# A change to a kernel

A Trainium2 kernel in Tile. Each change is traced through the code before it is run; then its result is given, and at the end why.

## The inputs

From the reference program:

~~~python
D_MODEL = 1024
BATCH = 1
SEQ = 1024
DEPTH = 1
SSD_D_INNER = 1024
SSD_HEAD_DIM = 64
SSD_HEADS = SSD_D_INNER // SSD_HEAD_DIM
SSD_GROUPS = 2
SSD_D_STATE = 128
SSD_CONV = 4
SSD_CHUNK = 128
SSD_CONV_DIM = SSD_D_INNER + 2 * SSD_GROUPS * SSD_D_STATE
SSD_NORM_EPS = 1e-5
DA_HEADS = 8
DA_HEAD_DIM = 64
DA_WIDTH = DA_HEADS * 2 * DA_HEAD_DIM
ROPE_THETA = 500000.0
ROPE_DIM = DA_HEAD_DIM // 4
Q_BLOCK = 128
SUBLN_EPS = 1e-5
D_FF = 2816
FFN_CONV = 3
N_BRANCH = 2
NORM_EPS = 1e-6
IN_SPLITS = (
    SSD_D_INNER,
    SSD_D_INNER + SSD_CONV_DIM,
    SSD_D_INNER + SSD_CONV_DIM + SSD_HEADS,
    SSD_D_INNER + SSD_CONV_DIM + SSD_HEADS + DA_WIDTH,
    SSD_D_INNER + SSD_CONV_DIM + SSD_HEADS + 2 * DA_WIDTH,
    SSD_D_INNER + SSD_CONV_DIM + SSD_HEADS + 3 * DA_WIDTH,
)
IN_WIDTH = SSD_D_INNER + SSD_CONV_DIM + SSD_HEADS + 3 * DA_WIDTH + N_BRANCH * D_MODEL
kernel_name = 'hybrid_ssd_diffattn_gated_convffn'
~~~

The reference program's inputs, by name, type and shape:

~~~text
x: float32 [1, 1024, 1024]
c: float32 [1, 1024]
w_ada: float32 [1, 1024, 6144]
b_ada: float32 [1, 6144]
pre_norm1_w: float32 [1, 1024]
w_in: float32 [1, 1024, 7696]
conv_ssd_w: float32 [1, 4, 1536]
conv_ssd_b: float32 [1, 1536]
dt_bias: float32 [1, 16]
a_log: float32 [1, 16]
d_skip: float32 [1, 16]
ssd_norm_w: float32 [1, 1024]
w_ssd_o: float32 [1, 1024, 1024]
lambda_q1: float32 [1, 64]
lambda_k1: float32 [1, 64]
lambda_q2: float32 [1, 64]
lambda_k2: float32 [1, 64]
subln_w: float32 [1, 128]
w_attn_o: float32 [1, 1024, 1024]
w_out: float32 [1, 1024, 1024]
post_norm1_w: float32 [1, 1024]
pre_norm2_w: float32 [1, 1024]
w_up: float32 [1, 1024, 5632]
conv_ffn_w: float32 [1, 3, 5632]
conv_ffn_b: float32 [1, 5632]
w_down: float32 [1, 2816, 1024]
post_norm2_w: float32 [1, 1024]
~~~

## The kernel

This version passes the check below. Parts that the changes do not touch are left out, as marked.

~~~python
import math
from collections import deque
from contextlib import ExitStack
import numpy as np
import concourse.bass as bass
import concourse.tile as tile
from concourse import mybir
from concourse._compat import with_exitstack
F32 = mybir.dt.float32
F32R = mybir.dt.float32r
AF = mybir.ActivationFunctionType
ALU = mybir.AluOpType
AX = mybir.AxisListType
P = 128
D = 1024
S = 1024
HALF = 512
KD = D // P
NH = 16
NFF = 22
# ... lines 21 to 23 left out
V_B1S, V_B1C, V_PN1, V_CW, V_CB, V_SN, V_SUB, V_FW, V_FB = 0, 8, 16, 24, 72, 84, 92, 93, 225
NVEC = 269
R_DTB, R_AL, R_DS, R_LAM = 0, 16, 32, 48
NROW = 48 + 256
class Slots:
    def __init__(self, pool, n):
        self.pool = pool
        self.free_list = list(range(n))
        self.of = {}
    def get(self, name, dtype=F32, shape=(P, D)):
        k = self.free_list.pop(0)
# ... lines 35 to 40 stand in the diff
    def put(self, *tiles):
        for t in tiles:
            k, _ = self.of.pop(id(t))
            self.free_list.append(k)
@with_exitstack
def kernel_body(ctx: ExitStack, tc: tile.TileContext, a: dict, out: bass.AP, dbg=None):
    nc = tc.nc
    V, A, G, T, SP = nc.vector, nc.scalar, nc.gpsimd, nc.tensor, nc.sync
    cp = ctx.enter_context(tc.tile_pool(name="cp", bufs=1))
    wp = ctx.enter_context(tc.tile_pool(name="wp", bufs=1))
    sp = ctx.enter_context(tc.tile_pool(name="sp", bufs=1))
    pp = ctx.enter_context(tc.tile_pool(name="pp", bufs=1, space=bass.MemoryType.PSUM))
    dp = ctx.enter_context(tc.tile_pool(name="dp", bufs=1, space=bass.MemoryType.DRAM))
    SL = Slots(sp, NSLOT)
    def const(name, shape, dtype=F32):
        return cp.tile(shape, dtype, tag=name, name=name)
    def ps_mm(name):
        return pp.tile([P, 2, HALF], F32, tag="mm", name=name, bufs=2)
    def ps_wa(name):
        return pp.tile([P, HALF], F32, tag="wa", name=name, bufs=2)
    def ps_wb(name):
        return pp.tile([P, HALF], F32, tag="wb", name=name, bufs=1)
    def ps_wc(name):
        return pp.tile([P, HALF], F32, tag="wc", name=name, bufs=1)
    def split(hi, lo, raw):
        A.activation(hi, raw, AF.Copy)
        V.tensor_tensor(lo, raw, hi.bitcast(F32), op=ALU.subtract)
    def load_block(ap, name):
        raw = wp.tile([P, KD, P], F32, tag="wraw", name=f"{name}_raw", bufs=3)
        SP.dma_start(raw.rearrange("p k c -> p (k c)"), ap)
        hi = wp.tile([P, KD, P], F32R, tag="whi", name=f"{name}_hi", bufs=4)
        lo = wp.tile([P, KD, P], F32R, tag="wlo", name=f"{name}_lo", bufs=4)
        split(hi, lo, raw)
        return hi, lo
    def load_moving(src, k0, nk, c0, w, name):
        raw = wp.tile([P, nk, w], F32, tag="wraw", name=f"{name}_raw", bufs=3)
        SP.dma_start(raw, src[k0 * P : (k0 + nk) * P, c0 : c0 + w].rearrange("(k p) c -> p k c", p=P))
        hi = wp.tile([P, nk, w], F32R, tag="whi", name=f"{name}_hi", bufs=4)
        lo = wp.tile([P, nk, w], F32R, tag="wlo", name=f"{name}_lo", bufs=4)
        split(hi, lo, raw)
        return hi, lo
    def mm3(ps, pairs):
        n = len(pairs)
        for i, ((lh, ll), (rh, rl)) in enumerate(pairs):
            T.matmul(ps, lh, rh, start=(i == 0), stop=False)
            T.matmul(ps, lh, rl, start=False, stop=False)
            T.matmul(ps, ll, rh, start=False, stop=(i == n - 1))
    def block_half(ps, w, x, half):
        mm3(ps, [((w[0][:, k, :], w[1][:, k, :]), (x[k][half][:, 0, :], x[k][half][:, 1, :])) for k in range(KD)])
    def new_hl(name):
        return SL.get(name, F32R, (P, 2, HALF))
# ... lines 92 to 96 left out
    ident = const("ident", [P, P])
    SP.dma_start(ident, a["ident"])
    vec = const("vec", [P, NVEC])
# ... lines 100 to 102 left out
    nhalf = const("nhalf", [P, 8])
    V.memset(nhalf, -0.5)
    def rstd_of(dst, ss, mean_scale, eps):
        V.tensor_scalar(dst, ss, mean_scale, eps, op0=ALU.mult, op1=ALU.add)
        G.tensor_tensor(dst, dst, nhalf[:, : dst.shape[-1]], op=ALU.pow)
# ... lines 108 to 127 left out
        A.activation(junk, xts[i], AF.Square, accum_out=ss1[:, i : i + 1])
# ... lines 129 to 179 left out
        ps = (ps_wb, ps_wc)[n_h % 2](f"xtr{k}_{half}")
# ... lines 181 to 185 left out
        A.activation(xh, ps, AF.Identity, scale=a1[:, k : k + 1], bias=sh1[:, k : k + 1])
# ... lines 187 to 189 left out
    raw0 = [wp.tile([P, KD, P], F32, tag="wraw", name=f"wf{b}_raw", bufs=3) for b in range(3)]
# ... lines 191 to 201 left out
    EN = mybir.EngineType
    with tc.manual_schedule(engines={EN.PE, EN.DVE, EN.Activation, EN.SP}):
# ... lines 204 to 218 left out
        low = make_h(0, 0)
        V.tensor_copy(w0[0][0], raw0[0])
        V.tensor_tensor(w0[0][1], raw0[0], w0[0][0].bitcast(F32), op=ALU.subtract)
# ... lines 222 to 233 left out
        sums = [(j, k) for j in range(2, KD) for k in range(KD)]
        units = [(1, 0), (0, 1), (1, 1)] + [(k, h) for k in range(2, KD) for h in range(2)]
# ... lines 236 to 273 left out
    sel = const("sel_r", [P, NH], F32R)
    V.tensor_copy(sel, selr)
    zd = [dp.tile([P, D], F32, tag=f"zd{i}", name=f"zd{i}") for i in range(8)]
    vd = [dp.tile([P, D], F32, tag=f"vd{i}", name=f"vd{i}") for i in range(8)]
    yd = [dp.tile([P, D], F32, tag=f"yd{i}", name=f"yd{i}") for i in range(8)]
    gsd = [dp.tile([P, S], F32, tag=f"gsd{j}", name=f"gsd{j}") for j in range(8)]
    gad = [dp.tile([P, S], F32, tag=f"gad{j}", name=f"gad{j}") for j in range(8)]
    msd = [dp.tile([P, S], F32, tag=f"msd{j}", name=f"msd{j}") for j in range(8)]
# ... lines 282 to 288 stand in the diff
    kld = [dp.tile([64, S], F32, tag=f"kld{m}", name=f"kld{m}") for m in range(NH)]
    rowd = [dp.tile([1, D], F32, tag=f"rowd{i}", name=f"rowd{i}") for i in range(4)]
    def gate_out(ps, half, dst):
        e = vev[:, half, :]
        A.activation(e, ps, AF.Tanh, scale=0.5)
        SP.dma_start(dst[:, half * HALF : (half + 1) * HALF], e)
    for half in range(2):
# ... lines 296 to 298 left out
        for half in range(2):
# ... lines 300 to 305 left out
    nrow = SL.get("nrow")
    def ada_load(u):
        r, k = divmod(u, KD)
        SP.dma_start(adas[u % 4], a["w_ada"][k * P : (k + 1) * P, (r + 2) * D : (r + 3) * D])
    def ada_sum(u):
        r, k = divmod(u, KD)
        acc = accr[r % 2]
        if k == 0:
            V.tensor_scalar(acc, adas[u % 4], scl[:, 0:1], None, op0=ALU.mult)
        else:
# ... lines 316 to 332 stand in the diff
    def down_sums(k):
        for i in range(2):
            r0 = (k + KF * i) * P
            G.dma_start(wdr[i].rearrange("p h c -> p (h c)"), a["w_down"][r0 : r0 + P, :])
        (b11, b12), (b21, b22) = [(t[:, 0, :], t[:, 1, :]) for t in wdr]
        t1, t2, t3, t4 = wds[0][:, 0, :], wds[0][:, 1, :], wds[1][:, 0, :], wds[1][:, 1, :]
        G.tensor_tensor(t1, b12, b11, op=ALU.subtract)
        G.tensor_tensor(t2, b22, t1, op=ALU.subtract)
        G.tensor_tensor(t3, b22, b12, op=ALU.subtract)
        G.tensor_tensor(t4, b21, t2, op=ALU.subtract)
        for i in range(2):
            G.dma_start(wtd[("12", "34")[i]][:, k, :, :], wds[i])
# ... lines 345 to 347 left out
    with tc.manual_schedule(engines={EN.PE}):
        for b in range(12):
# ... lines 350 to 353 left out
            else:
                w = load_block(a["w_xbc"][b], f"wx{b}")
                ps = ps_mm(f"xbc{b}")
# ... lines 357 to 360 left out
            cw = vec[:, V_CW + 4 * b : V_CW + 4 * b + 4]
            A.activation(u, pf, AF.Identity, scale=cw[:, 3:4], bias=vec[:, V_CB + b : V_CB + b + 1])
            for d in (1, 2, 3):
                V.scalar_tensor_tensor(u[:, d:], pf[:, : S - d], cw[:, 3 - d : 4 - d], u[:, d:], op0=ALU.mult, op1=ALU.add)
# ... lines 365 to 372 stand in the diff
                    rows_done += 1
                for _ in range(4 if b in (5, 9) else 3):
                    ada_sum(n_ada)
# ... lines 376 to 389 left out
    dtr, dt, la, acum, ea, cd, dte, sp0_ = (sm1[:, n] for n in range(8))
    acx = sm2[:, 0:256].rearrange("p (c h) -> p c h", c=8)
    sp1_ = sm2[:, 256:384]
# ... lines 393 to 405 stand in the diff
            mm3(ps, [((hT[k][half][:, 0, tsl], hT[k][half][:, 1, tsl]), (wz[k // 2][0][:, k % 2, :], wz[k // 2][1][:, k % 2, :])) for k in range(KD)])
            lo = 0
            if c0 == 0:
                lo = NH
                V.tensor_tensor(dtr[:, i, :], ps[:, :NH], rows[:, R_DTB : R_DTB + NH], op=ALU.add)
            e = ev[n_ev % 2]
            n_ev += 1
            n = wdt - lo
            A.activation(e[:, 0, :n], ps[:, lo:], AF.Tanh, scale=0.5)
# ... lines 415 to 422 left out
    t1 = sp1_
# ... lines 424 to 426 left out
    V.tensor_scalar(t1, t0, 2.0, None, op0=ALU.add)
    V.reciprocal(t1, t1)
    V.tensor_tensor(t0, t0, t1, op=ALU.mult)
    V.tensor_tensor(t1, t0, t0, op=ALU.mult)
# ... lines 431 to 433 left out
        V.tensor_tensor(dtf, dtf, t1, op=ALU.mult)
        V.tensor_scalar(dtf, dtf, 2.0 / m, None, op0=ALU.add)
    V.tensor_tensor(dtf, dtf, t0, op=ALU.mult)
    V.scalar_tensor_tensor(dtf, x_, 0.0, dtf, op0=ALU.max, op1=ALU.add)
# ... lines 438 to 453 left out
    for half in range(2):
# ... lines 455 to 478 left out
    def run_bg(n):
        for _ in range(min(n, len(bg))):
            tag, f_ = bg.popleft()
            f_()
            finished.add(tag)
    def need(tag):
        while tag not in finished:
# ... lines 486 to 488 left out
        raw = wp.tile([P, 2, HALF], F32, tag="wraw", name=f"wv{vh}_{kp}_raw", bufs=3)
# ... lines 490 to 492 left out
        hi = wp.tile([P, 2, HALF], F32R, tag="whi", name=f"wv{vh}_{kp}_hi", bufs=4)
        lo = wp.tile([P, 2, HALF], F32R, tag="wlo", name=f"wv{vh}_{kp}_lo", bufs=4)
        wv[vh, kp] = hi, lo
        def high(k):
            return lambda: A.activation(hi[:, k], raw[:, k], AF.Copy)
        def low(k):
            return lambda: V.tensor_tensor(lo[:, k], raw[:, k], hi[:, k].bitcast(F32), op=ALU.subtract)
# ... lines 500 to 526 left out
    for kp in range(4):
# ... lines 528 to 530 left out
    def fill(n):
        for _ in range(n):
            next(stream, None)
# ... lines 534 to 542 left out
        pm = ps_mm(f"px{c}_{g}")
# ... lines 544 to 557 left out
        pm = ps_mm(f"pb{c}_{g}")
# ... lines 559 to 579 left out
        py = ps_wb(f"py{c}_{g}")
# ... lines 581 to 624 left out
    with tc.manual_schedule(engines={mybir.EngineType.PE, mybir.EngineType.DVE, mybir.EngineType.Activation}):
# ... lines 626 to 656 left out
        ps = ps_mm(f"gs{j}")
        for half in range(2):
            block_half(ps[:, half, :], w, hT, half)
        for half in range(2):
# ... lines 661 to 682 left out
        for dst, src in ((khi_, khd), (klo_, kld)):
# ... lines 684 to 693 left out
        ps = ps_wa(f"ytr{k}_{half}")
# ... lines 695 to 705 left out
    thl = [[SL.get(f"th{n}{i}", F32R) for n in ("hi", "lo")] for i in range(2)]
# ... lines 707 to 714 left out
        ps = ps_mm(f"{kind}p{b}")
        for half in range(2):
# ... lines 717 to 735 left out
    qst, kst, klo = [[[SL.get(f"{n}0_{s}", F32R) for s in range(2)]] for n in ("qst", "kst", "klo")]
# ... lines 737 to 740 left out
    with tc.manual_schedule(engines={EN.SP, EN.PE}):
# ... lines 742 to 765 left out
    V.reduce_sum(lams, lamt, axis=AX.X)
# ... lines 767 to 771 left out
    vt = [SL.get(f"vt{i}", F32, (P, 8, P)) for i in range(2)]
    for t, n in ((qst, "qst"), (kst, "kst"), (klo, "klo")):
        t.append([SL.get(f"{n}1_{s}", F32R) for s in range(2)])
    thl = [[SL.get(f"tq{n}{i}", F32R) for n in ("hi", "lo")] for i in range(2)]
    pt_ = [[SL.get(f"p{b}_{s}") for s in range(2)] for b in range(2)]
    aTs = [SL.get(f"aT{i}", F32, (P, 2, 4, P)) for i in range(1)]
    osb = SL.get("osb", F32, (P, 2, 4, P))
    gev = SL.get("gev", F32, (P, 2, HALF))
# ... lines 780 to 793 left out
            raws[n] = wp.tile([P, KD, P], F32, tag="wraw", name=f"{kind}{j}_raw", bufs=3)
# ... lines 795 to 799 left out
        raw = raws.pop(n)
        hi = wp.tile([P, KD, P], F32R, tag="whi", name=f"{kind}{j}_hi", bufs=4)
        lo = wp.tile([P, KD, P], F32R, tag="wlo", name=f"{kind}{j}_lo", bufs=4)
        splits[n] = hi, lo
        def part(k0):
            return lambda: V.tensor_tensor(lo[:, k0 : k0 + 4], raw[:, k0 : k0 + 4], hi[:, k0 : k0 + 4].bitcast(F32), op=ALU.subtract)
        def high(k0):
            return lambda: A.activation(hi[:, k0 : k0 + 4], raw[:, k0 : k0 + 4], AF.Copy)
# ... lines 808 to 854 left out
    def fill(n):
        for _ in range(n):
            next(stream, None)
# ... lines 858 to 862 left out
        L, bq, tsl = (i + 1) * P, i % 2, slice(i * P, (i + 1) * P)
        pr = pt_[bq]
# ... lines 865 to 894 left out
        pr = pt_[bq]
# ... lines 896 to 905 left out
    def transposes(t, k0):
        j, i = items[t]
        nk = min(4, i + 1 - k0)
# ... lines 909 to 924 left out
    def norm_o(j, grp):
        po, r0 = po_of[j, grp], rsm[:, grp, :, 0]
        A.copy(ob, po)
        def first():
# ... lines 929 to 934 left out
        def second():
            V.tensor_tensor(sqt, sqt, r0, op=ALU.mult)
            V.tensor_tensor(ob, ob, sqt[:, :, None].broadcast_to([P, 4, P]), op=ALU.mult)
        bg.extendleft([(("norm", j, grp), second), (None, lambda: None), (None, first), (None, lambda: None), (None, squares)])
    def out_o(j, grp):
        need(("norm", j, grp))
        ptr = ps_wb(f"ot{j}_{grp}")
        for qi in range(4):
            T.transpose(ptr[:, qi * P : (qi + 1) * P], ob[:, qi, :], ident)
        A.activation(oe, ptr, AF.Copy, scale=subw)
# ... lines 945 to 951 stand in the diff
        for _ in range(NFIRST - 6):
            fill(1)
            run_bg(2)
        probs(0, scores(0), 0)
        fill(6)
        pend = None
        for t, (j, i) in enumerate(items):
            quota = (j * sum(share) + sum(share[: i + 1])) * nfill // (8 * sum(share)) - done
# ... lines 960 to 982 left out
            fill(quota - f1 - f2)
            run_bg(1)
            emitted["values"] += 1
            if j < 7 and i == (4 if j == 0 else 3):
                load_heads(j + 1)
            if i % 4 == 3:
                norm_o(j, i // 4)
# ... lines 990 to 1001 stand in the diff
        for j in range(8):
            SP.dma_start(dbg["att"][j], atd[j])
# ... lines 1004 to 1022 stand in the diff
        for half in range(2):
            block_half(ps[:, half, :], w, oT, half)
        for half in range(2):
            hsl = slice(half * HALF, (half + 1) * HALF)
# ... lines 1027 to 1205 stand in the diff
        s1, s2, s3, s4 = gsum[0][:, 0, :], gsum[0][:, 1, :], gsum[1][:, 0, :], gsum[1][:, 1, :]
        G.tensor_tensor(s1, l21, l22, op=ALU.add)
# ... lines 1208 to 1215 stand in the diff
    KP = (KF + 1) // 2
    gst = [SL.get(f"gst{i}", F32, (P, 2, HALF)) for i in range(2)]
    gop = [[[SL.get(f"g{b}_{kp}_{n}", F32R, (P, 2, HALF)) for n in ("hi", "lo")] for kp in range(KP)] for b in range(2)]
    g2r = SL.get("g2r")
# ... lines 1220 to 1222 left out
    ssf = const("ssf", [P, 8, 2])
    rsf = const("rsf", [P, 8])
    SP.dma_start(g2r, rowd[3].broadcast_to([P, D]))
    bX = [ps_wa("dx0"), ps_wa("dx1"), ps_wb("dx2"), ps_wc("dx3")]
    mmx = [ps_mm(f"dy{i}") for i in range(2)]
    bY = [mmx[i // 2][:, i % 2, :] for i in range(4)]
    downs = (("a11", "b11", bX), ("a12", "b21", bY), ("s2", "t2", bX), ("s1", "t1", bY), ("s3", "t3", bX), ("s4", "b22", bY), ("a22", "t4", bX))
    n_st = 0
    def left_part(p, kp):
        nonlocal n_st
        if p >= len(downs):
            return
        nk = min(2, KF - 2 * kp)
# ... lines 1236 to 1242 stand in the diff
        nk = min(2, KF - 2 * kp)
        if n[0] == "b":
            r, c = int(n[1]) - 1, int(n[2]) - 1
            return load_moving(a["w_down"], r * KF + 2 * kp, nk, c * HALF, HALF, f"wd{n}_{kp}")
        raw = wp.tile([P, 2, HALF], F32, tag="wraw", name=f"wd{n}_{kp}_raw", bufs=3)
        i = int(n[1]) - 1
        SP.dma_start(raw[:, :nk], wtd[("12", "34")[i // 2]][:, 2 * kp : 2 * kp + nk, i % 2, :])
        hi = wp.tile([P, 2, HALF], F32R, tag="whi", name=f"wd{n}_{kp}_hi", bufs=4)
        lo = wp.tile([P, 2, HALF], F32R, tag="wlo", name=f"wd{n}_{kp}_lo", bufs=4)
        split(hi[:, :nk], lo[:, :nk], raw[:, :nk])
        return hi, lo
    def finish(i, ch, src, junk):
        csl = slice(ch * HALF, (ch + 1) * HALF)
        o = fo[i][:, csl]
        A.activation(junk, src, AF.Square, accum_out=ssf[:, i, ch : ch + 1])
        V.tensor_tensor(o, src, g2r[:, csl], op=ALU.mult)
    def write_out(i):
        r_ = rsf[:, i : i + 1]
# ... lines 1261 to 1265 left out
    for kp in range(KP):
        left_part(0, kp)
    for p, (ln, rn, bank) in enumerate(downs):
        wd = {}
        more = rn in ("t2", "t3", "t4", "b22")
# ... lines 1271 to 1273 left out
        for kp, q in sched:
# ... lines 1275 to 1277 left out
            tsl = slice(q * P, (q + 1) * P)
            gh, gl = gop[p % 2][kp]
            for kk in range(min(2, KF - 2 * kp)):
                k = 2 * kp + kk
                wh, wl = wd[kp][0][:, kk, :], wd[kp][1][:, kk, :]
# ... lines 1283 to 1315 left out
    b_ada = f("b_ada")
    taps = lambda w: w.reshape(w.shape[0], -1, 128).transpose(2, 1, 0).reshape(128, -1)
    vec = np.concatenate(
        [cols(b_ada[:1024]), cols(b_ada[1024:2048]), cols(f("pre_norm1_w")), taps(f("conv_ssd_w")), cols(f("conv_ssd_b")),
         cols(f("ssd_norm_w")), cols(f("subln_w")), taps(f("conv_ffn_w")), cols(f("conv_ffn_b"))], axis=1)
    rows = np.concatenate([f("dt_bias"), f("a_log"), f("d_skip"), f("lambda_q1"), f("lambda_k1"), f("lambda_q2"), f("lambda_k2")])[None]
    norms = np.stack([f("post_norm1_w"), f("pre_norm2_w"), f("pre_norm2_w"), f("post_norm2_w")])
# ... lines 1323 to 1365 left out
~~~

## The check

Each version is built for the chip and then run in the instruction-level simulator with its race detector on. The run must end, and the outputs must be finite and agree with the reference within bounds. A version can fail by a data race, a semaphore race, a deadlock, NaN or inf, wrong values, a read of memory that it has not written, or a refusal by the build. The simulator fills memory that was never written with NaN and refuses most reads of bytes that still belong to an earlier tile. Tile gives a tile its slot at its first write; tiles of one tag take their slots in the order in which the code first writes them, while other ready work may be reordered; a deadlock over slots is found when the kernel is built. The race detector takes semaphore waits and drains, with what follows from them, as order. Queue order serves between TensorE's matmuls and transposes, except in the row-tile case below; on another engine it does not order a compute instruction's write after an earlier compute instruction's read, whatever the distance. It also counts as data races, when nothing orders them, two engines on one PSUM bank and 32-partition quadrant, reads included; two matmuls from different row tiles of one tiling mode into one bank and quadrant; and two Pool instructions in which different Q7 cores both read or both write the same 16 partitions, the cores being counted from each operand's start partition. A wait on an engine's compute instruction covers its earlier compute instructions. Most reads of SBUF or PSUM bytes last written under another tensor's name are refused, padding included.

## Change 1, to the kernel above

~~~diff
--- before.py
+++ after.py
@@ -35,6 +35,9 @@
         t = self.pool.tile(list(shape), dtype, tag=f"s{k}", name=name, bufs=1)
         self.of[id(t)] = (k, t)
         return t
+    def take(self, old, *args):
+        self.put(old)
+        return self.get_last(*args)
     def get_last(self, *args):
         self.free_list.insert(0, self.free_list.pop())
         return self.get(*args)
@@ -282,7 +285,8 @@
     atd = [dp.tile([P, S], F32, tag=f"atd{j}", name=f"atd{j}") for j in range(8)]
     x1d = [dp.tile([P, D], F32, tag=f"x1d{i}", name=f"x1d{i}") for i in range(8)]
     KF = NFF // 2
-    gld = {n: dp.tile([P, KF, HALF], F32, tag=f"gld_{n}", name=f"gld_{n}") for n in ("a11", "a12", "a22", "s1", "s2", "s3", "s4")}
+    gld = {n: dp.tile([P, KF, HALF], F32, tag=f"gld_{n}", name=f"gld_{n}") for n in ("a11", "a12", "a22")}
+    gld |= {n: dp.tile([P, KF, 2, HALF], F32, tag=f"gld_{n}", name=f"gld_{n}") for n in ("s12", "s34")}
     wtd = {n: dp.tile([P, KF, 2, HALF], F32, tag=f"wtd_{n}", name=f"wtd_{n}") for n in ("12", "34")}
     qd = [dp.tile([P, S], F32, tag=f"qd{m}", name=f"qd{m}") for m in range(NH)]
     khd = [dp.tile([64, S], F32, tag=f"khd{m}", name=f"khd{m}") for m in range(NH)]
@@ -316,17 +320,20 @@
             V.scalar_tensor_tensor(acc, adas[u % 4], scl[:, k : k + 1], acc, op0=ALU.mult, op1=ALU.add)
     def ada_row(r):
         g, acc = r + 2, accr[r % 2]
-        SP.dma_start(brow, a["b_ada"][0:1, g * D : (g + 1) * D].broadcast_to([P, D]))
+        br, nr = brow[0:1, :], nrow[0:1, :]
+        SP.dma_start(br, a["b_ada"][0:1, g * D : (g + 1) * D])
         if g != 3:
-            SP.dma_start(nrow, a["norms"][r : r + 1, :].broadcast_to([P, D]))
+            SP.dma_start(nr, a["norms"][r : r + 1, :])
         for half in range(2):
             pr = (ps_wb, ps_wc)[half](f"adar{g}_{half}")
             hsl = slice(half * HALF, (half + 1) * HALF)
             T.matmul(pr, ones, acc[:, hsl], start=True, stop=True)
-            V.tensor_tensor(brow[:, hsl], pr, brow[:, hsl], op=ALU.add)
+            V.tensor_tensor(br[:, hsl], pr[0:1, :], br[:, hsl], op=ALU.add)
         if g != 3:
-            V.scalar_tensor_tensor(brow, brow, 1.0 if g == 4 else 0.0, nrow, op0=ALU.add, op1=ALU.mult)
-        SP.dma_start(rowd[r], brow[0:1, :])
+            V.scalar_tensor_tensor(br, br, 1.0 if g == 4 else 0.0, nr, op0=ALU.add, op1=ALU.mult)
+        if r == 0:
+            V.tensor_scalar(br, br, 0.5, None, op0=ALU.mult)
+        SP.dma_start(rowd[r], br)
     brow = SL.get("brow")
     wdr = [SL.get_last(f"wdr{i}", F32, (P, 2, HALF)) for i in range(2)]
     wds = [SL.get_last(f"wds{i}", F32, (P, 2, HALF)) for i in range(2)]
@@ -365,8 +372,11 @@
             o = SL.get(f"xbcT{b}")
             A.activation(o, u, AF.Silu)
             xbcT.append(o)
-            if b >= 2 and b % 2 == 0:
-                down_sums(b // 2 - 1)
+            if b == 6:
+                for t_ in wdr:
+                    V.tensor_copy(t_[:, 0, 0:1], u[:, 0:1])
+            if b >= 6 and b % 2 == 0:
+                down_sums(b // 2 - 3)
             if b >= 2:
                 while rows_done < n_ada // KD:
                     ada_row(rows_done)
@@ -393,13 +403,13 @@
     cbm = sm2[:, 384:640].rearrange("p (g l) -> p g l", g=2)
     btok = sm2[:, 640:896].rearrange("p (g l) -> p g l", g=2)
     ev = [SL.get(f"ev{i}", F32, (P, 2, HALF)) for i in range(2)]
-    n_ev, n_dn = 0, 5
+    n_ev, n_dn = 0, 3
     for c0, wdt in ((0, 346), (346, 346), (692, 348)):
         wz = [load_moving(a["w_zdt"], 2 * kp, 2, c0, wdt, f"wz{c0}_{kp}") for kp in range(4)]
         for i in range(8):
             ps = ps_mm(f"z{c0}_{i}")[:, 0, :wdt]
             half, q = divmod(i, 4)
-            if q == 0:
+            if q == 0 or (q == 2 and c0 < 692 and half == 0):
                 down_sums(n_dn)
                 n_dn += 1
             tsl = slice(q * P, (q + 1) * P)
@@ -945,7 +955,7 @@
         SP.dma_start(atd[j][:, grp * HALF : (grp + 1) * HALF], oe)
     NFIRST, NLAST = 20, 20
     nfill = sum(2 * KD for _ in blocks) - NFIRST - NLAST
-    share = [3, 4, 5, 4, 5, 5, 5, 4]
+    share = [5, 4, 4, 4, 5, 5, 5, 4]
     load_heads(0)
     done = 0
     with tc.manual_schedule(engines={mybir.EngineType.PE, mybir.EngineType.DVE, mybir.EngineType.Activation}):
@@ -990,12 +1000,38 @@
                 pend = (j, i // 4)
             elif i % 4 == 2:
                 pend = None
-        fill(16)
-        out_o(*pend)
-        fill(NLAST)
+        SL.put(*thl[0], *thl[1], *qst[0], *kst[0], *klo[0], vt[0], *pt_[0], *qst[1], *kst[1], *klo[1], *pt_[1], vt[1], *aTs)
+        oT = [[None] * 2 for _ in range(KD)]
+        stg = [SL.get(f"stg{i}", F32, (P, 2, HALF)) for i in range(2)]
+        parts = [(k, half) for half in range(2) for k in range(KD)]
+        def att_in(n):
+            k, half = parts[n]
+            SP.dma_start(stg[n // 2 % 2][:, n % 2, :], atd[k][:, half * HALF : (half + 1) * HALF])
+        def att_split(n):
+            k, half = parts[n]
+            st = stg[n // 2 % 2][:, n % 2, :]
+            oT[k][half] = new_hl(f"oT{k}_{half}")
+            split(oT[k][half][:, 0, :], oT[k][half][:, 1, :], st)
+            if n + 4 < len(parts) - 1:
+                att_in(n + 4)
+        for n in range(4):
+            att_in(n)
+        n_att = 0
+        for n in range(16 + NLAST):
+            if n == 12:
+                out_o(*pend)
+            fill(1)
+            run_bg(1)
+            if n % 2 == 1 and n >= 5 and n_att < len(parts) - 1:
+                att_split(n_att)
+                n_att += 1
         run_bg(len(bg))
-    for t_ in (*thl[0], *thl[1], *qst[0], *kst[0], *klo[0], vt[0], *pt_[0], *qst[1], *kst[1], *klo[1], *pt_[1], vt[1], *aTs, osb, gev):
-        SL.put(t_)
+        while n_att < len(parts) - 1:
+            att_split(n_att)
+            n_att += 1
+        att_in(len(parts) - 1)
+        att_split(len(parts) - 1)
+    SL.put(osb, gev, *stg)
     for k in range(KD):
         SL.put(*hT[k])
     if dbg is not None and "att" in dbg:
@@ -1004,19 +1040,19 @@
     if dbg is not None and "ms" in dbg:
         for j in range(8):
             SP.dma_start(dbg["ms"][j], msd[j])
-    oT = [[new_hl(f"oT{k}_{h}") for h in range(2)] for k in range(KD)]
-    stg = [SL.get(f"stg{i}") for i in range(2)]
-    for half in range(2):
-        for k in range(KD):
-            st = stg[k % 2][:, half * HALF : (half + 1) * HALF]
-            SP.dma_start(st, atd[k][:, half * HALF : (half + 1) * HALF])
-            split(oT[k][half][:, 0, :], oT[k][half][:, 1, :], st)
     mT = [[new_hl(f"mT{k}_{h}") for h in range(2)] for k in range(KD)]
+    wo = [[None] * 4 for _ in range(2)]
     gth = SL.get("gth2")
     mst = SL.get("mst")
     mt = SL.get("mt")
     for j in range(8):
         w = load_block(a["w_attn_o"][j], f"wao{j}")
+        if 2 <= j < 6:
+            kp = j - 2
+            raw = wp.tile([P, 2, HALF], F32, tag="wraw", name=f"wo1_{kp}_raw", bufs=3)
+            SP.dma_start(raw, a["w_out"][2 * kp * P : (2 * kp + 2) * P, HALF:].rearrange("(k p) c -> p k c", p=P))
+            wo[1][kp] = (new_hl(f"wo1_{kp}_hi"), new_hl(f"wo1_{kp}_lo"))
+            split(*wo[1][kp], raw)
         ps = ps_mm(f"ao{j}")
         SP.dma_start(gth, gad[j])
         SP.dma_start(mst, msd[j])
@@ -1027,179 +1063,94 @@
             V.scalar_tensor_tensor(mt[:, hsl], gth[:, hsl], 1.0, ps[:, half, :], op0=ALU.add, op1=ALU.mult)
             V.tensor_tensor(mt[:, hsl], mt[:, hsl], mst[:, hsl], op=ALU.add)
             split(mT[j][half][:, 0, :], mT[j][half][:, 1, :], mt[:, hsl])
-    SL.put(*stg, gth, mst, mt)
+    SL.put(gth, mst, mt)
     for k in range(KD):
         SL.put(*oT[k])
-    wo = [[None] * 4 for _ in range(2)]
     for kp in range(4):
         wo[0][kp] = load_moving(a["w_out"], 2 * kp, 2, 0, HALF, f"wo0_{kp}")
-    for kp in range(4):
-        raw = wp.tile([P, 2, HALF], F32, tag="wraw", name=f"wo1_{kp}_raw", bufs=3)
-        SP.dma_start(raw, a["w_out"][2 * kp * P : (2 * kp + 2) * P, HALF:].rearrange("(k p) c -> p k c", p=P))
-        wo[1][kp] = (new_hl(f"wo1_{kp}_hi"), new_hl(f"wo1_{kp}_lo"))
-        split(*wo[1][kp], raw)
     g1r = SL.get("g1r")
-    sh2r = SL.get("sh2r")
-    a2r = SL.get("a2r")
-    for t, r in ((g1r, 0), (sh2r, 1), (a2r, 2)):
-        SP.dma_start(t, rowd[r].broadcast_to([P, D]))
+    SP.dma_start(g1r, rowd[0].broadcast_to([P, D]))
+    sh2c = const("sh2c", [P, KD])
+    a2c = const("a2c", [P, KD])
+    for t, r in ((sh2c, 1), (a2c, 2)):
+        SP.dma_start(t, rowd[r].rearrange("o (k p) -> p (o k)", p=P))
     KH = KD // 2
     HB = {n: [None] * KH for n in ("b11", "b21", "t2", "t1", "t3", "b22", "t4")}
-    xr = [SL.get(f"xr{i}") for i in range(4)]
-    tms = [SL.get(f"tm{i}") for i in range(2)]
-    ssm = const("ssm", [P, 8, 2])
-    rsm2 = const("rsm2", [P, 8])
-    for half in range(2):
-        for q in range(4):
-            i = 4 * half + q
-            tsl = slice(q * P, (q + 1) * P)
-            x1, tm = xr[q], tms[q % 2]
-            SP.dma_start(x1, a["x"][i * P : (i + 1) * P, :])
-            if i < 6:
-                pm = ps_mm(f"mix{i}")
-                pcs = [pm[:, 0, :], pm[:, 1, :]]
-            else:
-                pcs = [(ps_wa, ps_wb)[i - 6](f"mix{i}_0"), (ps_wa, ps_wc)[i - 6](f"mix{i}_1")]
-            for ch in range(2):
-                mm3(pcs[ch], [((mT[k][half][:, 0, tsl], mT[k][half][:, 1, tsl]), (wo[ch][k // 2][0][:, k % 2, :], wo[ch][k // 2][1][:, k % 2, :])) for k in range(KD)])
-            for ch in range(2):
-                A.activation(tm[:, ch * HALF : (ch + 1) * HALF], pcs[ch], AF.Square, accum_out=ssm[:, i, ch : ch + 1])
-            r_ = rsm2[:, i : i + 1]
-            V.tensor_tensor(r_, ssm[:, i, 0:1], ssm[:, i, 1:2], op=ALU.add)
-            rstd_of(r_, r_, 1.0 / (4 * D), 1e-6)
-            V.tensor_scalar(r_, r_, 0.5, None, op0=ALU.mult)
-            for ch in range(2):
-                csl = slice(ch * HALF, (ch + 1) * HALF)
-                V.scalar_tensor_tensor(tm[:, csl], pcs[ch], r_, g1r[:, csl], op0=ALU.mult, op1=ALU.mult)
-            V.tensor_tensor(tm, x1, tm, op=ALU.add)
-            SP.dma_start(x1d[i], tm)
-            A.activation(x1, tm, AF.Square, accum_out=ssm[:, i, 0:1])
-            rstd_of(r_, ssm[:, i, 0:1], 1.0 / D, 1e-6)
-            V.scalar_tensor_tensor(x1, tm, r_, a2r, op0=ALU.mult, op1=ALU.mult)
-            V.tensor_tensor(x1, x1, sh2r, op=ALU.add)
-        for k in range(KD):
-            SL.put(mT[k][half])
-        if half == 0:
-            hraw = [SL.get(f"hraw{k}", F32, (P, 2, HALF)) for k in range(KH)]
-            for k in range(KD):
-                ps = ps_wa(f"h2tr{k}_{half}")
-                for q in range(4):
-                    T.transpose(ps[:, q * P : (q + 1) * P], xr[q][:, k * P : (k + 1) * P], ident)
-                n, kk = ("b11", k) if k < KH else ("b21", k - KH)
-                b = HB[n][kk] = new_hl(f"{n}_{kk}")
-                A.copy(b[:, 0, :], ps)
-                A.copy(hraw[kk][:, k // KH, :], ps)
-                V.tensor_tensor(b[:, 1, :], hraw[kk][:, k // KH, :], b[:, 0, :].bitcast(F32), op=ALU.subtract)
     order = (("b11", "X"), ("b21", "Z"), ("t2", "X"), ("t1", "Y"), ("t3", "X"), ("b22", "Y"), ("t4", "X"))
-    hls = [SL.get(f"hls{i}") for i in range(2)]
-    hlk = [SL.of[id(t)][0] for t in hls]
+    fbs = [h * KF + k for k in range(KF) for h in range(2)]
     n_hl = 0
     wraws, banks = {}, {}
-    def hl_tile(name):
+    def hl_split(fb, n, left):
         nonlocal n_hl
         i = n_hl % 10
         n_hl += 1
+        name = f"wu{fb}_{n}"
         if i < 2:
-            return sp.tile([P, 2, KH, P], F32R, tag=f"s{hlk[i]}", name=name, bufs=1)
-        return wp.tile([P, 2, KH, P], F32R, tag=("whi", "wlo")[i % 2], name=name, bufs=4)
+            hl = sp.tile([P, 2, KH, P], F32R, tag=f"s{SL.of[id(hls[i])][0]}", name=name, bufs=1)
+        else:
+            hl = wp.tile([P, 2, KH, P], F32R, tag=("whi", "wlo")[i % 2], name=name, bufs=4)
+        split(hl[:, 0], hl[:, 1], left)
+        return hl
     def up_raw(b):
         if b not in wraws:
             wraws[b] = wp.tile([P, KD, P], F32, tag="wraw", name=f"wu{b}_raw", bufs=3)
             SP.dma_start(wraws[b].rearrange("p k c -> p (k c)"), a["w_up"][b])
         return wraws[b]
-    def up_product(fb, n, bk, left):
-        hl = hl_tile(f"wu{fb}_{n}")
-        split(hl[:, 0], hl[:, 1], left)
-        out_, more = banks[fb][bk], bk in banks[fb]["seen"]
-        banks[fb]["seen"].add(bk)
-        for k in range(KH):
+    def up_sums(eng, fb, sab, names, later_=False):
+        (a11, a12), (a21, a22) = [(up_raw(b)[:, :KH, :], up_raw(b)[:, KH:, :]) for b in (fb, NFF + fb)]
+        sums = {
+            "t2": [lambda: eng.tensor_tensor(sab[0][:, 0], a21, a22, op=ALU.add), lambda: eng.tensor_tensor(sab[0][:, 1], sab[0][:, 0], a11, op=ALU.subtract)],
+            "t3": [lambda: eng.tensor_tensor(sab[1][:, 0], a11, a21, op=ALU.subtract)],
+            "b22": [lambda: eng.tensor_tensor(sab[1][:, 1], a12, sab[0][:, 1], op=ALU.subtract)],
+        }
+        todo = [o for n in names for o in sums.get(n, [])]
+        if later_:
+            return todo
+        for o in todo:
+            o()
+    def up_left(fb, sab, n):
+        if n == "t4":
+            return up_raw(NFF + fb)[:, KH:, :]
+        if n in ("b11", "b21"):
+            return up_raw(fb)[:, :KH, :] if n == "b11" else up_raw(fb)[:, KH:, :]
+        i, j = {"t2": (0, 1), "t1": (0, 0), "t3": (1, 0), "b22": (1, 1)}[n]
+        return sab[i][:, j]
+    def up_mms(fb, n, bk, hl, ks, first=False, end=KH - 1):
+        out_ = banks[fb][bk]
+        more = not first
+        for k in ks:
             wh, wl = hl[:, 0, k, :], hl[:, 1, k, :]
             xh_, xl_ = HB[n][k][:, 0, :], HB[n][k][:, 1, :]
-            T.matmul(out_, wh, xh_, start=(k == 0 and not more), stop=False, skip_group_check=more)
+            T.matmul(out_, wh, xh_, start=(k == 0 and first), stop=False, skip_group_check=more)
             T.matmul(out_, wh, xl_, start=False, stop=False, skip_group_check=more)
-            T.matmul(out_, wl, xh_, start=False, stop=(k == KH - 1), skip_group_check=more)
+            T.matmul(out_, wl, xh_, start=False, stop=(k == end), skip_group_check=more)
+    def up_banks(fb):
+        mm = ps_mm(f"up{fb}")
+        banks[fb] = {"X": mm[:, 0, :], "Z": mm[:, 1, :]}
     def up_first(fb):
-        mm = ps_mm(f"up{fb}")
-        banks[fb] = {"X": mm[:, 0, :], "Z": mm[:, 1, :], "seen": set()}
-        for h, (n, bk) in enumerate(order[:2]):
-            up_product(fb, n, bk, up_raw(fb)[:, KH * h : KH * (h + 1), :])
-    fbs = [h * KF + k for k in range(KF) for h in range(2)]
-    for fb in fbs[:2]:
-        up_first(fb)
-    for kp in range(4):
-        SL.put(*wo[1][kp])
-    SL.put(g1r, sh2r, a2r, *tms)
-    for k in range(KH):
-        for n in ("t2", "t1", "b22", "t3", "t4"):
-            HB[n][k] = new_hl(f"{n}_{k}")
-    htm = [SL.get(f"htm{i}", F32, (P, HALF)) for i in range(2)]
-    for k in range(KH):
-        pss = []
-        for r in range(2):
-            ps = (ps_wa if r == 0 else (ps_wb, ps_wc)[k % 2])(f"h2tr{k + KH * r}_1")
-            for q in range(4):
-                T.transpose(ps[:, q * P : (q + 1) * P], xr[q][:, (k + KH * r) * P : (k + KH * r + 1) * P], ident)
-            pss.append(ps)
-        p12, p22 = pss
-        r1, r2, tb = hraw[k][:, 0, :], hraw[k][:, 1, :], htm[k % 2]
-        hl = lambda n: (HB[n][k][:, 0, :], HB[n][k][:, 1, :])
-        V.tensor_tensor(r1, p12, r1, op=ALU.subtract)
-        V.tensor_tensor(tb, p22, r1, op=ALU.subtract)
-        split(*hl("t2"), tb)
-        split(*hl("t1"), r1)
-        split(*hl("b22"), p22)
-        A.copy(r1, p12)
-        V.tensor_tensor(r1, p22, r1, op=ALU.subtract)
-        split(*hl("t3"), r1)
-        V.tensor_tensor(r2, r2, tb, op=ALU.subtract)
-        split(*hl("t4"), r2)
-    SL.put(*xr, *hraw, *htm)
-    sab = [SL.get(f"sab{i}", F32, (P, 2, KH, P)) for i in range(2)]
-    evs = [SL.get(f"evs{i}", F32, (P, 2, HALF)) for i in range(2)]
-    cgv = [[SL.get(f"c{n}{i}") for n in ("g", "v")] for i in range(2)]
-    ug = [SL.get(f"ug{i}") for i in range(2)]
-    uv = SL.get("uv")
-    gsum = [SL.get(f"gsum{i}", F32, (P, 2, HALF)) for i in range(2)]
-    for n_fb, fb in enumerate(fbs):
+        up_banks(fb)
+        for n, bk in order[:2]:
+            hl = hl_split(fb, n, up_left(fb, None, n))
+            up_mms(fb, n, bk, hl, range(KH), True)
+    def up_conv(n_fb, step):
+        fb = fbs[n_fb]
         cg, cv = cgv[n_fb % 2]
-        e1, e2 = evs[n_fb % 2][:, 0, :], evs[n_fb % 2][:, 1, :]
-        if n_fb >= 2:
-            up_first(fb)
-        bank = banks[fb]
-        raw = [up_raw(fb), up_raw(NFF + fb)]
-        a11, a12, a21, a22 = raw[0][:, :KH, :], raw[0][:, KH:, :], raw[1][:, :KH, :], raw[1][:, KH:, :]
-        s1, s2, s3, s4 = sab[0][:, 0], sab[0][:, 1], sab[1][:, 0], sab[1][:, 1]
-        sums = {"t2": ((s1, a21, a22, ALU.add), (s2, s1, a11, ALU.subtract)), "t3": ((s3, a11, a21, ALU.subtract),), "b22": ((s4, a12, s2, ALU.subtract),)}
-        left = {"t2": s2, "t1": s1, "t3": s3, "b22": s4, "t4": a22}
-        A.copy(e1, bank["X"])
-        V.tensor_tensor(cg[:, :HALF], bank["Z"], e1, op=ALU.add)
-        bank["Y"] = ps_wa(f"upy{fb}")
-        for n, bk in order[2:]:
-            for o, x_0, x_1, op in sums.get(n, ()):
-                V.tensor_tensor(o, x_0, x_1, op=op)
-            up_product(fb, n, bk, left[n])
-            if n == "t2":
-                A.copy(e2, bank["X"])
-            elif n == "t1":
-                A.copy(e1, bank["Y"])
-            elif n == "t3":
-                V.tensor_tensor(cv[:, HALF:], bank["X"], e1, op=ALU.add)
-            elif n == "b22":
-                V.tensor_tensor(cg[:, HALF:], bank["Y"], e2, op=ALU.add)
-            else:
-                A.copy(cv[:, :HALF], bank["X"])
         g_ = ug[n_fb % 2]
-        for u, c_, b in ((g_, cg, fb), (uv, cv, NFF + fb)):
+        if step < 4:
+            u, c_, b = ((g_, cg, fb), (uv, cv, NFF + fb))[step // 2]
             fw = vec[:, V_FW + 3 * b : V_FW + 3 * b + 3]
-            A.activation(u, c_, AF.Identity, scale=fw[:, 2:3], bias=vec[:, V_FB + b : V_FB + b + 1])
-            for d in (1, 2):
-                V.scalar_tensor_tensor(u[:, d:], c_[:, : S - d], fw[:, 2 - d : 3 - d], u[:, d:], op0=ALU.mult, op1=ALU.add)
-        A.activation(g_, g_, AF.Gelu_apprx_tanh)
+            d = step % 2 + 1
+            if d == 1:
+                A.activation(u, c_, AF.Identity, scale=fw[:, 2:3], bias=vec[:, V_FB + b : V_FB + b + 1])
+            V.scalar_tensor_tensor(u[:, d:], c_[:, : S - d], fw[:, 2 - d : 3 - d], u[:, d:], op0=ALU.mult, op1=ALU.add)
+            if step == 2:
+                A.activation(g_, g_, AF.Gelu_apprx_tanh)
+            return
         V.tensor_tensor(g_, g_, uv, op=ALU.mult)
         k = fb % KF
         if fb < KF:
             SP.dma_start(gld["a11"][:, k, :], g_[:, :HALF])
-            continue
+            return
         SP.dma_start(gld["a12"][:, k, :], g_[:, :HALF])
         SP.dma_start(gld["a22"][:, k, :], g_[:, HALF:])
         (l11, l21), (l12, l22) = [(t[:, :HALF], t[:, HALF:]) for t in ug]
@@ -1208,8 +1159,281 @@
         G.tensor_tensor(s2, s1, l11, op=ALU.subtract)
         G.tensor_tensor(s3, l11, l21, op=ALU.subtract)
         G.tensor_tensor(s4, l12, s2, op=ALU.subtract)
-        for n, t in (("s1", s1), ("s2", s2), ("s3", s3), ("s4", s4)):
-            SP.dma_start(gld[n][:, k, :], t)
+        for i, n in enumerate(("s12", "s34")):
+            G.dma_start(gld[n][:, k, :, :], gsum[i])
+    xr = [SL.get(f"xr{i}") for i in range(4)]
+    tms = [SL.get(f"tm{i}") for i in range(2)]
+    ssm = const("ssm", [P, 8, 2])
+    ssx = const("ssx", [P, 8, 2])
+    rsm2 = const("rsm2", [P, 8])
+    pms = [None] * 8
+    def load_res(i):
+        SP.dma_start(xr[i], a["x"][i * P : (i + 1) * P, :])
+        pms[i] = ps_mm(f"mix{i}")
+    def mix_mms(i, ch, ks):
+        half, q = divmod(i, 4)
+        tsl = slice(q * P, (q + 1) * P)
+        for k in ks:
+            xh_, xl_ = mT[k][half][:, 0, tsl], mT[k][half][:, 1, tsl]
+            wh, wl = [t[:, k % 2, :] for t in wo[ch][k // 2]]
+            o = pms[i][:, ch, :]
+            T.matmul(o, xh_, wh, start=(k == 0), stop=False)
+            T.matmul(o, xh_, wl, start=False, stop=False)
+            T.matmul(o, xl_, wh, start=False, stop=(k == KD - 1))
+    def mix_square(i, ch):
+        A.activation(tms[i % 2][:, ch * HALF : (ch + 1) * HALF], pms[i][:, ch, :], AF.Square, scale=1.0 / 64, accum_out=ssm[:, i, ch : ch + 1])
+    def rstd_row(i, ss):
+        r_ = rsm2[:, i : i + 1]
+        V.scalar_tensor_tensor(r_, ss[:, i, 0:1], 1e-6, ss[:, i, 1:2], op0=ALU.add, op1=ALU.add)
+        G.tensor_tensor(r_, r_, nhalf[:, 0:1], op=ALU.pow)
+    def mix_end(i, between=lambda: None):
+        r_ = rsm2[:, i : i + 1]
+        x1, tm = xr[i], tms[i % 2]
+        rstd_row(i, ssm)
+        between()
+        for ch in range(2):
+            csl = slice(ch * HALF, (ch + 1) * HALF)
+            V.scalar_tensor_tensor(tm[:, csl], pms[i][:, ch, :], r_, g1r[:, csl], op0=ALU.mult, op1=ALU.mult)
+            V.tensor_tensor(tm[:, csl], x1[:, csl], tm[:, csl], op=ALU.add)
+            A.activation(x1[:, csl], tm[:, csl], AF.Square, scale=1.0 / 32, accum_out=ssx[:, i, ch : ch + 1])
+        SP.dma_start(x1d[i], tm)
+        between()
+        rstd_row(i, ssx)
+        between()
+        V.tensor_scalar(x1, tm, r_, None, op0=ALU.mult)
+    part = lambda t, k: t[k // 2][:, k % 2, :]
+    col = lambda k: dict(scale=a2c[:, k : k + 1], bias=sh2c[:, k : k + 1])
+    def first_half(k):
+        ps = ps_wa(f"h2tr{k}_0")
+        for q in range(4):
+            T.transpose(ps[:, q * P : (q + 1) * P], xr[q][:, k * P : (k + 1) * P], ident)
+        n, kk = ("b11", k) if k < KH else ("b21", k - KH)
+        b = HB[n][kk] = new_hl(f"{n}_{kk}")
+        hr = part((hb1, hb2)[k // KH], kk)
+        A.activation(b[:, 0, :], ps, AF.Identity, **col(k))
+        A.activation(hr, ps, AF.Identity, **col(k))
+        if k < KH:
+            A.activation(part(r1s, k), ps, AF.Copy, scale=a2c[:, k : k + 1])
+        V.tensor_tensor(b[:, 1, :], hr, b[:, 0, :].bitcast(F32), op=ALU.subtract)
+    two = fbs[:2]
+    hls2 = [{}, {}]
+    trs = {}
+    w_next = []
+    def w_split(i, n):
+        hls2[i][n] = hl_split(two[i], n, up_left(two[i], sab2[i], n))
+    def w_one():
+        if w_next:
+            w_split(*w_next.pop(0))
+    def turn(k):
+        ps = [ps_wa(f"h2tr{k}_1") if k % 2 == 0 else ps_wb(f"h2tr{k}_1"), ps_wa(f"h2tr{k + KH}_1") if k % 2 == 0 else ps_wc(f"h2tr{k + KH}_1")]
+        for r in range(2):
+            for q in range(4):
+                T.transpose(ps[r][:, q * P : (q + 1) * P], xr[q + 4][:, (k + KH * r) * P : (k + KH * r + 1) * P], ident)
+        trs[k] = ps
+    def high(n, k, src):
+        A.activation(HB[n][k][:, 0, :], src, AF.Copy)
+    def low(n, k, src):
+        V.tensor_tensor(HB[n][k][:, 1, :], src, HB[n][k][:, 0, :].bitcast(F32), op=ALU.subtract)
+    def both(n, bk, ks, first=False, end=KH - 1):
+        for i, fb in enumerate(two):
+            up_mms(fb, n, bk, hls2[i][n], ks, first, end)
+    def minus_b11(k):
+        V.scalar_tensor_tensor(part(r1s, k), trs[k][0], a2c[:, k : k + 1], part(r1s, k), op0=ALU.mult, op1=ALU.subtract)
+        A.activation(part(c22, k), trs[k][1], AF.Identity, **col(k + KH))
+    def t2_sum(k):
+        V.tensor_tensor(part(tbs, k), part(c22, k), part(r1s, k), op=ALU.subtract)
+        high("t2", k, part(tbs, k))
+    low_t2 = lambda k: low("t2", k, part(tbs, k))
+    with tc.manual_schedule(engines={EN.PE, EN.DVE, EN.Activation, EN.Pool}):
+        k0, k1 = range(KH), range(KH, KD)
+        units = list(range(KD))
+        w_sums = []
+        for i in range(8):
+            if i == 0:
+                for j in range(2):
+                    load_res(j)
+                for j in range(2):
+                    mix_mms(j, 1, range(KD))
+                for j in range(2):
+                    mix_square(j, 1)
+                mix_mms(0, 0, range(KD))
+                mix_square(0, 0)
+                continue
+            if i == 1:
+                mix_mms(1, 0, k0)
+                mix_end(0)
+                mix_mms(1, 0, k1)
+                mix_square(1, 0)
+                continue
+            if i == 4:
+                xr += [SL.get(f"xr{q + 4}") for q in range(4)]
+            load_res(i)
+            for n, (ch, ks) in enumerate(((0, k0), (0, k1), (1, k0), (1, k1))):
+                mix_mms(i, ch, ks)
+                if n == 0:
+                    mix_end(i - 1)
+                    if i == 7:
+                        for o in w_sums:
+                            o()
+                elif i == 4 and n == 1:
+                    for k in range(KD):
+                        SL.put(mT[k][0])
+                    hb1 = [SL.get(f"hb1{i}", F32, (P, 2, HALF)) for i in range(2)]
+                    hb2 = [SL.get(f"hb2{i}", F32, (P, 2, HALF)) for i in range(2)]
+                    r1s = [SL.get(f"hr1{i}", F32, (P, 2, HALF)) for i in range(2)]
+                if i in (5, 6):
+                    for _ in range(1 + (i == 5 and n == 3)):
+                        if units:
+                            first_half(units.pop(0))
+                if i == 6 and n == 2:
+                    SL.put(*xr[:4])
+                    hls = [SL.get(f"hls{i}") for i in range(2)]
+                    wv1 = SL.get("wv1_raw", F32, (P, KD, P))
+                    sab2 = [[SL.get(f"sab0{i}", F32, (P, 2, KH, P)) for i in range(2)], [SL.get("sab10", F32, (P, 2, KH, P))]]
+                    for m, fb in enumerate(two):
+                        up_raw(fb)
+                        if m == 1:
+                            wraws[NFF + fb] = wv1
+                            SP.dma_start(wv1.rearrange("p k c -> p (k c)"), a["w_up"][NFF + fb])
+                        else:
+                            up_raw(NFF + fb)
+                    w_sums = up_sums(G, two[0], sab2[0], ("t2",), True) + up_sums(G, two[1], sab2[1], ("t2",), True) + up_sums(G, two[0], sab2[0], ("t3", "b22"), True)
+                if n == 1:
+                    mix_square(i, 0)
+                if i == 6 and n == 3:
+                    w_split(0, "b11")
+                    w_split(1, "b11")
+                    for _ in range(2):
+                        w_sums.pop(0)()
+                if i == 7 and n == 1:
+                    for j, m in ((0, "b21"), (1, "b21"), (0, "t2")):
+                        w_split(j, m)
+            mix_square(i, 1)
+        for k in range(KD):
+            SL.put(mT[k][1])
+        for kp in range(4):
+            SL.put(*wo[1][kp])
+        sab2[1].append(SL.get("sab11", F32, (P, 2, KH, P)))
+        evs = [SL.get(f"evs{i}", F32, (P, 2, HALF)) for i in range(2)]
+        tbs = [SL.get(f"htb{i}", F32, (P, 2, HALF)) for i in range(2)]
+        c22 = [SL.get(f"hc22{i}", F32, (P, 2, HALF)) for i in range(2)]
+        for n in ("t2", "t1"):
+            for k in range(KH):
+                HB[n][k] = new_hl(f"{n}_{k}")
+        up_banks(two[0])
+        for n, bk in order[:2]:
+            up_mms(two[0], n, bk, hls2[0][n], range(KH), True)
+        w_next = [(1, "t2"), (0, "t1"), (1, "t1")]
+        mix_end(7, w_one)
+        SL.put(g1r, *tms)
+        A.copy(evs[0][:, 0, :], banks[two[0]]["X"])
+        up_banks(two[1])
+        up_mms(two[1], "b11", "X", hls2[1]["b11"], range(KH), True)
+        turn(0)
+        turn(1)
+        A.copy(evs[1][:, 0, :], banks[two[1]]["X"])
+        up_mms(two[1], "b21", "Z", hls2[1]["b21"], range(KH), True)
+        for k in range(2):
+            minus_b11(k)
+            t2_sum(k)
+        turn(2)
+        low_t2(0)
+        both("t2", "X", [0])
+        low_t2(1)
+        turn(3)
+        SL.put(*xr[4:])
+        for k in range(KH):
+            HB["t3"][k] = new_hl(f"t3_{k}")
+        minus_b11(2)
+        t2_sum(2)
+        both("t2", "X", [1])
+        minus_b11(3)
+        low_t2(2)
+        both("t2", "X", [2])
+        t2_sum(3)
+        low_t2(3)
+        both("t2", "X", [3])
+        down_k = range(KH - 1, -1, -1)
+        for k in down_k:
+            G.tensor_tensor(part(hb1, k), part(tbs, k), part(hb1, k), op=ALU.subtract)
+        for k in range(KH):
+            G.tensor_tensor(part(hb2, k), part(hb2, k), part(tbs, k), op=ALU.subtract)
+        for k in range(KH):
+            high("t1", k, part(r1s, k))
+            low("t1", k, part(r1s, k))
+            if k == 1:
+                for i, fb in enumerate(two):
+                    A.copy(evs[i][:, 1, :], banks[fb]["X"])
+        for fb in two:
+            banks[fb]["Y"] = ps_wa(f"upy{fb}")
+        for k in range(KH):
+            both("t1", "Y", [k], True)
+        cgv = [[SL.get(f"c{n}{i}") for n in ("g", "v")] for i in range(2)]
+        for i, fb in enumerate(two):
+            V.tensor_tensor(cgv[i][0][:, :HALF], banks[fb]["Z"], evs[i][:, 0, :], op=ALU.add)
+        for o in up_sums(V, two[1], sab2[1], ("t3", "b22"), True):
+            o()
+        for i in range(2):
+            w_split(i, "t3")
+        for k in range(KH):
+            HB["b22"][k] = SL.take((r1s, tbs)[k // 2][k % 2], f"b22_{k}", F32R, (P, 2, HALF))
+        for k in down_k:
+            high("t3", k, part(hb1, k))
+            low("t3", k, part(hb1, k))
+        for i, fb in enumerate(two):
+            A.copy(evs[i][:, 0, :], banks[fb]["Y"])
+        for k in down_k:
+            both("t3", "X", [k], end=0)
+        for i in range(2):
+            w_split(i, "b22")
+        for k in range(KH):
+            high("b22", k, part(c22, k))
+            low("b22", k, part(c22, k))
+            both("b22", "Y", [k])
+        for i, fb in enumerate(two):
+            V.tensor_tensor(cgv[i][1][:, HALF:], banks[fb]["X"], evs[i][:, 0, :], op=ALU.add)
+        for i in range(2):
+            w_split(i, "t4")
+        for k in range(KH):
+            HB["t4"][k] = SL.take((c22, hb1)[k // 2][k % 2], f"t4_{k}", F32R, (P, 2, HALF))
+        for k in range(KH):
+            high("t4", k, part(hb2, k))
+            low("t4", k, part(hb2, k))
+        for i, fb in enumerate(two):
+            up_mms(fb, "t4", "X", hls2[i]["t4"], range(KH))
+        for i, fb in enumerate(two):
+            V.tensor_tensor(cgv[i][0][:, HALF:], banks[fb]["Y"], evs[i][:, 1, :], op=ALU.add)
+            A.copy(cgv[i][1][:, :HALF], banks[fb]["X"])
+    SL.put(*hb2, *sab2[1], wv1)
+    sab = sab2[0]
+    ug = [SL.get(f"ug{i}") for i in range(2)]
+    uv = SL.get("uv")
+    gsum = [SL.get(f"gsum{i}", F32, (P, 2, HALF)) for i in range(2)]
+    for n_fb, fb in enumerate(fbs):
+        cg, cv = cgv[n_fb % 2]
+        if n_fb >= 2:
+            e1, e2 = evs[n_fb % 2][:, 0, :], evs[n_fb % 2][:, 1, :]
+            up_first(fb)
+            bank = banks[fb]
+            A.copy(e1, bank["X"])
+            V.tensor_tensor(cg[:, :HALF], bank["Z"], e1, op=ALU.add)
+            bank["Y"] = ps_wa(f"upy{fb}")
+            for n, bk in order[2:]:
+                up_sums(V, fb, sab, (n,))
+                hl = hl_split(fb, n, up_left(fb, sab, n))
+                up_mms(fb, n, bk, hl, range(KH), n == "t1")
+                if n == "t2":
+                    A.copy(e2, bank["X"])
+                elif n == "t1":
+                    A.copy(e1, bank["Y"])
+                elif n == "t3":
+                    V.tensor_tensor(cv[:, HALF:], bank["X"], e1, op=ALU.add)
+                elif n == "b22":
+                    V.tensor_tensor(cg[:, HALF:], bank["Y"], e2, op=ALU.add)
+                else:
+                    A.copy(cv[:, :HALF], bank["X"])
+        for step in range(5):
+            up_conv(n_fb, step)
     for n, _ in order:
         SL.put(*HB[n])
     SL.put(*sab, *hls, *cgv[0], *cgv[1], *evs, *ug, uv, *gsum)
@@ -1236,7 +1460,9 @@
         st = gst[n_st % 2]
         n_st += 1
         hi, lo = gop[p % 2][kp]
-        SP.dma_start(st[:, :nk], gld[downs[p][0]][:, 2 * kp : 2 * kp + nk, :])
+        n = downs[p][0]
+        src = gld[n] if n[0] == "a" else gld["s12" if n in ("s1", "s2") else "s34"][:, :, 1 - int(n[1]) % 2, :]
+        SP.dma_start(st[:, :nk], src[:, 2 * kp : 2 * kp + nk, :])
         split(hi[:, :nk], lo[:, :nk], st[:, :nk])
     def right_part(p, kp):
         n = downs[p][1]
~~~

### Trace

1. The hunks in order.
- `take`: puts a tile and gets the same slot back.
- `gld`: `s1..s4` become `s12`, `s34` with a pair axis.
- `ada_row`: one partition only, row 0 halved.
- `down_sums` starts at b = 6 after a one-column write of `wdr`; `n_dn` becomes 3.
- `share[0]` and `share[2]` change.
- The attention tail frees tiles early and loads and splits `oT` there.
- The attention output loop also loads `wo[1]`.
- `g1r` stays a row; `sh2c`, `a2c` become columns.
- The mix, second norm, transposes and first two up blocks become one hand-ordered section.
- The up loop is split into helpers; `left_part` reads `s12`/`s34`.

2. `take`: `put` appends slot k, and `get_last` moves the last entry to the front and pops it. The same slot returns.

3. `ada_row`. Are unwritten rows read? Both DMAs write `[0:1, :]`, the adds read `pr[0:1, :]`, and the output DMA sends `br`. For r = 0 the row is halved; the old `V.tensor_scalar(r_, r_, 0.5...)` is gone, so the factor moved. For g = 3 the norm is still skipped.

4. `down_sums` count: b = 6, 8, 10 give 0, 1, 2. In the z loop, q == 0 gives two per `c0`, six in all, and `q == 2 and c0 < 692 and half == 0` adds two: indices 3 to 10, all 11. The copy into `wdr` is followed by a whole-tile DMA, so no stale value survives. Closed.

5. Attention tail. Is `atd` read before it is written? `parts` is half 0 for k = 0..7, then half 1. The first four loads are heads 0 to 3. In the loop n + 4 reaches 14 at most, that is (6, 1). Only (7, 1), index 15, depends on the last `out_o(*pend)` at n = 12; its `att_in` comes after the loop. Splits run at n = 5, 7, ..., 33: fifteen of them. Staging: index n uses `stg[n // 2 % 2][:, n % 2, :]`, and n + 4 has the same place, loaded after split n in the code. Index 15 reuses index 11's place.

6. Early `SL.put`: could freed tiles still be used? The printed tail uses `ob`, `oe`, `sqt` and the fills; `osb` and `gev` are not freed until later. The bodies at 780-793 and 929-934 are left out and do not contradict this. The list frees 23 slots; 2 + 16 are taken.

7. Slot peaks. The old up loop held HB 28, sab 2, hls 2, evs 2, cgv 4, ug 2, uv 1, gsum 2 = 43, so `NSLOT` is at least 43. New: the output loop holds oT 16 + mT 16 + wo 8 + 3 = 43. In the mix, mT 16 + wo 8 + g1r + xr 4 + tms 2 = 31; four more `xr` give 35; freeing eight mT gives 27; hb1, hb2, r1s give 33; eight HB give 41. Units run 5 at i = 5 and 3 by i = 6, n = 2, so `xr[:4]` goes after its last transpose: 37, then hls, wv1 and three sab give 43. Later: 27 after the frees, 34, 42 with t2 and t1, 39, 35, t3 39, cgv 43. After the section: 38, plus five = 43. It fits exactly everywhere.

8. Mix numbers. Scale 1/64 squared is 1/4096 = 1/(4D); 1/32 squared is 1/1024 = 1/D. `rstd_row` adds both halves and 1e-6 once, then Pool raises to -0.5. The applied half is in `g1r`. `xr` is then tm·r, and the affine is applied after the transpose per partition: `rearrange("o (k p) -> p (o k)")` puts element kP + p at [p, k], and the strides 1024 and 128 merge. One descriptor per element is slow but legal.

9. Algebra. `r1s` first holds a2·h without the bias; `minus_b11` computes a2·p12 minus it, so the bias cancels: p12 - b11. tbs = c22 - r1s matches t2. hb1 = tbs - hb1 = p22 - p12, which is t3. hb2 = b21 - tbs is t4. The weight sums s1..s4 match the old table, and `up_left` maps t1 to s1, t2 to s2, t3 to s3, b22 to s4.

10. Accumulation flags. The Trainium skill's PSUM page says the first matmul of a group clears its bank's bits and later ones without the flag add. X starts at b11 k = 0, Z at b21, Y at t1 with `start=(k == 0 and first)`; t2, t3, t4 on X and b22 on Y never start. X, Z, Y are separate banks. For t3, k runs 3..0 with `end=0`. Copies: `evs[.][0]` = X after b11; cg low = Z + it; `evs[.][1]` = X after t2; `evs[.][0]` = Y only after cg low was read; cv high before t4. All agree with the loop below.

11. Deadlock in hand order. Tag `mm`: mix6 is released by `mix_end(6)` at i = 7, so up0 may write before `mix_end(7)`; up11 waits on `mix_end(7)`, whose `w_one` splits need Pool sums from i = 7 and `whi`/`wlo` slots of `wo[0]`, last read at (7, ch 0). At i = 7, n = 1, ch 0 is already finished. `turn(2)` needs the `wa` pair read by `minus_b11(0)`, earlier in order; `turn(3)` needs `minus_b11(1)`, also earlier. `upy` follows `minus_b11(2)`. No later instruction is waited for.

12. `hl_split` rotation: b11 pair in the hls slots, b21, t2, t1, t3 in four `whi` and four `wlo`, then b22 in hls and t4 as the fifth `whi`/`wlo`, whose predecessor b21 was read. Raw tiles: blocks 0, 22, 11 use the three `wraw`, and 33 sits in `wv1`, written by its DMA. `sab11` is appended before its t3 sums.

13. `take` targets: r1s last read by `low("t1")`, tbs by the Pool subtractions, c22 by `low("b22")`, hb1 by `low("t3")`; each precedes the first write of the taker. Sources of t4 are `hb2`, not taken.

14. PSUM sharing: in `minus_b11` VectorE reads one tile and ScalarE another; `first_half` has ScalarE only. Each VectorE instruction has one PSUM input. Pool touches SBUF only.

15. `left_part`: s1 gives index 0, s2 index 1, s3 index 0 of `s34`, s4 index 1, matching `gsum`. `up_conv` steps 0, 1 finish g_ before the Gelu of step 2, and step 4 multiplies after uv is done.

16. Weighing: no fault has been followed to a failure. The riskiest access is the reuse of slots inside the hand-ordered section, above all `SL.take` of r1s and tbs for b22, closed by the t1 reads and Pool subtractions that stand before `high("b22", ...)`. What remains uncertain is the left-out tail of `norm_o` and the exact slot count. A pass is the forecast.

Verdict before the run: it passes the check (chance of passing: 77 in 100).

### Result

The version passed the check. It also gave the right result on a Trainium2 chip.

## Why change 1 passed

A near version read memory that it had not written, or went out of bounds:

~~~text
RuntimeError: Attempt to read data for sbuf tensor xr7_9614 (id: 488) accessed memory that's potentially conflicting with
  - oT3_1_8746 (line 35, id: 401)
~~~

From that version to this one (the hunks that bear on the fault; 6 others are left out):

~~~diff
--- before.py
+++ after.py
@@ -1190,5 +1189,5 @@
     def mix_end(i, between=lambda: None):
         r_ = rsm2[:, i : i + 1]
-        x1, tm = xr[i % 4], tms[i % 2]
+        x1, tm = xr[i], tms[i % 2]
         rstd_row(i, ssm)
         between()
@@ -1268,5 +1267,5 @@
                 continue
             if i == 4:
-                xr = [SL.get(f"xr{q + 4}") for q in range(4)]
+                xr += [SL.get(f"xr{q + 4}") for q in range(4)]
             load_res(i)
             for n, (ch, ks) in enumerate(((0, k0), (0, k1), (1, k0), (1, k1))):
~~~

The place most likely to break is the hand-over of `xr` at `i == 4`. The order there is: four new tiles, `load_res(4)`, `mix_mms(4, 0, k0)`, then `mix_end(i - 1)`, that is `mix_end(3)`, which belongs to the first four tiles. `mix_end` looks `xr` up when it is called. The passing version extends the list (`xr += ...`) and indexes by the row, `x1, tm = xr[i], tms[i % 2]`, so `mix_end(3)` gets `xr3`, loaded by `load_res(3)`.

The near version rebound the name (`xr = [SL.get(f"xr{q + 4}") ...]`) and used `xr[i % 4]`. There `mix_end(3)` got the new list's entry 3, `xr7`, which `load_res(7)` fills only at `i == 7`. `V.tensor_tensor(tm[:, csl], x1[:, csl], tm[:, csl], op=ALU.add)` then reads it first, over a slot last written as `oT3_1`. The message names exactly this pair, `xr7` and `oT3_1`; that this add is the reader follows from the code, since the message names no instruction.

The rule that decides comes from the code (a closure reads the current binding) and from the check and the message (most reads of another tile's bytes are refused, this add's among them). The passing version also gave the right result on the chip.

The trace in hindsight. The verdict rests mainly on steps 7 to 13, whose slot counts, algebra, start flags and rotation recount correctly (43 at each stated peak; units 5 and 3), as do step 5's fifteen splits at n = 5 to 33. The trace never tested `mix_end(i - 1)` against the `xr` extension at `i == 4`, the place where the near version failed; step 7 counts the tiles but not which tile each late call gets, and step 16 names `SL.take` instead. Step 7's "It fits exactly everywhere" rests on `NSLOT`, which is left out, and step 6 on the left-out lines 929-934 in the middle of `norm_o`, which step 16 loosely calls its tail; the pass in the simulator settles both doubts there.

To carry over. When a change adds a second set of tiles under a name that closures read, find each delayed call, such as `mix_end(i - 1)`, that still belongs to the first set, and check which tile its index gives after the addition.
